# A change to a kernel

A Trainium2 kernel in raw Bass. Each change is traced through the code before it is run; then its result is given, and at the end why.

## The inputs

From the reference program:

~~~python
D_MODEL = 1024
BATCH = 1
SEQ = 512
DEPTH = 2
DEC_BATCH = 8
DEC_SEQ = 4
PAST_LEN = 1024
PAGE_SIZE = 128
HEAD_DIM = 64
N_HEADS_A = 8
N_KV_A = 2
KV_REP = N_HEADS_A // N_KV_A
WINDOW = 128
ROT_DIM = HEAD_DIM // 4
ROPE_THETA = 500000.0
ATTN_SCALE = HEAD_DIM ** -0.5
NEG_INF = -1e30
N_HEADS_B = 4
DK_B = 128
DV_B = 128
HGRN_CHUNK = 64
N_B_LAYERS = (DEPTH + 1) // 2
CONV_W = 31
N_KEYS = 128
N_EXPERTS = N_KEYS * N_KEYS
PEER_HEADS = 8
PEER_TOPK = 16
PEER_DKH = 128
PEER_BLOCK = 256
NORM_EPS = 1e-6
QA = N_HEADS_A * HEAD_DIM
KVA = N_KV_A * HEAD_DIM
QB = N_HEADS_B * DK_B
VB = N_HEADS_B * DV_B
IN0_SPLITS = (QA, QA + KVA, QA + 2 * KVA, QA + 2 * KVA + QB, QA + 2 * KVA + 2 * QB, QA + 2 * KVA + 2 * QB + VB)
IN0_WIDTH = QA + 2 * KVA + 2 * QB + 2 * VB
MIX0_WIDTH = QA + VB
kernel_name = 'hybrid_swa_hgrn2_conformer_peer_step'
_drawn_inputs = setup_inputs
def setup_inputs(seed: int = 0) -> dict:
    key = jax.random.key(seed)
    ks = jax.random.split(key, 26)
    f32 = jnp.float32
    nrm = lambda k, shape, scale: jax.random.normal(k, shape, f32) * scale
    return {
        'x_prompt': nrm(ks[0], (BATCH, SEQ, D_MODEL), 1.0),
        'x_sample': nrm(ks[1], (DEC_BATCH, DEC_SEQ, D_MODEL), 1.0),
        'cache_swa_k': nrm(ks[2], (DEC_BATCH, WINDOW, N_KV_A, HEAD_DIM), 1.0),
        'cache_swa_v': nrm(ks[3], (DEC_BATCH, WINDOW, N_KV_A, HEAD_DIM), 1.0),
        'state_hgrn': nrm(ks[4], (DEC_BATCH, N_HEADS_B, DK_B, DV_B), 0.5),
        'state_conv': nrm(ks[5], (DEC_BATCH, CONV_W - 1, D_MODEL), 0.5),
        'norm_mix_g': 1.0 + nrm(ks[6], (DEPTH, D_MODEL), 0.05),
        'norm_ffn_g': 1.0 + nrm(ks[7], (DEPTH, D_MODEL), 0.05),
        'w_in0': nrm(ks[8], (D_MODEL, IN0_WIDTH), D_MODEL ** -0.5),
        'attn_q_norm_g': 1.0 + nrm(ks[9], (HEAD_DIM,), 0.05),
        'attn_k_norm_g': 1.0 + nrm(ks[10], (HEAD_DIM,), 0.05),
        'attn_sinks': nrm(ks[11], (N_HEADS_A,), 0.5),
        'hgrn_lb': nrm(ks[12], (N_B_LAYERS + 1, QB), 0.5),
        'hgrn_o_norm_g': 1.0 + nrm(ks[13], (DV_B,), 0.05),
        'w_out0': nrm(ks[14], (MIX0_WIDTH, D_MODEL), MIX0_WIDTH ** -0.5),
        'conv_w_pw1': nrm(ks[15], (D_MODEL, 2 * D_MODEL), D_MODEL ** -0.5),
        'conv_b_pw1': nrm(ks[16], (2 * D_MODEL,), 0.02),
        'conv_w_dw': nrm(ks[17], (CONV_W, D_MODEL), CONV_W ** -0.5),
        'conv_b_dw': nrm(ks[18], (D_MODEL,), 0.02),
        'conv_ln_g': 1.0 + nrm(ks[19], (D_MODEL,), 0.05),
        'conv_ln_b': nrm(ks[20], (D_MODEL,), 0.02),
        'conv_w_pw2': nrm(ks[21], (D_MODEL, D_MODEL), D_MODEL ** -0.5),
        'peer_w_q': nrm(ks[22], (DEPTH, D_MODEL, PEER_HEADS * 2 * PEER_DKH), D_MODEL ** -0.5),
        'peer_keys': nrm(ks[23], (DEPTH, PEER_HEADS, 2, N_KEYS, PEER_DKH), PEER_DKH ** -0.5),
        'peer_u': nrm(ks[24], (DEPTH, N_EXPERTS, D_MODEL), D_MODEL ** -0.5),
        'peer_v': nrm(ks[25], (DEPTH, N_EXPERTS, D_MODEL), PEER_HEADS ** -0.5),
    }
def setup_inputs(seed=0):
    import zlib
    import numpy as np
    out = dict(_drawn_inputs(seed))
    spreads = {}
    factors = {'attn_sinks': 4.58, 'conv_b_pw1': 2.703, 'conv_ln_b': 3.026}
    for name, (base, spread) in spreads.items():
        noise = np.random.default_rng([zlib.crc32(name.encode()), seed]).standard_normal(out[name].shape)
        drawn = base * np.exp(spread * noise) if base else spread * noise
        out[name] = __import__('jax').numpy.asarray(drawn.astype(out[name].dtype))
    for name, factor in factors.items():
        out[name] = (out[name] * factor).astype(out[name].dtype)
    return out
~~~

## The kernel

This version passes the check below. Parts that the changes do not touch are left out, as marked.

~~~python
from contextlib import ExitStack
import concourse.bass as bass
from concourse import mybir
F32 = mybir.dt.float32
F32R = mybir.dt.float32r
U32 = mybir.dt.uint32
ALU = mybir.AluOpType
ACT = mybir.ActivationFunctionType
X = mybir.AxisListType.X
P = 128
D = 1024
KC = D // P
NP, NS, SB, ST = 512, 32, 8, 4
NT = NP + NS
# ... lines 15 to 20 left out
NBLK = NP // P
# ... lines 22 to 47 left out
AHEAD, FRONT = 48, 12
# ... lines 49 to 117 left out
CL = 32
DEC_AT = 19
CHUNKS = [(CL * c, CL) for c in range(NP // CL)] + [(NP + ST * b, ST) for b in range(SB)]
NPC = NP // CL
# ... lines 122 to 126 left out
PC = {}
_at = 0
for _n, _w in (("g_mix0", 8), ("g_ffn0", 8), ("g_mix1", 8), ("g_ffn1", 8), ("gq", 1), ("gk", 1), ("sink", 8),
               ("sinkd", 1), ("lb0", 4), ("lb1", 4), ("og", 1), ("b1", 16), ("wdw", 8 * CW), ("bdw", 8),
               ("lng", 8), ("lnb", 8)):
    PC[_n] = (_at, _w)
    _at += _w
NPAR = _at
CC = {"ident": (0, 128), "ones": (128, 128), "iota": (256, 128), "quad": (384, NS)}
NCON = 384 + NS
MC = {"blk": (0, 128), "rot": (128, 128), "band": (256, 256), "band0": (512, 256), "dec": (768, 132),
      "tri": (900, 128), "tri_s": (1028, NS), "rows": (1060, 8), "rows_s": (1068, 8),
      "cos": (1076, NT), "sin": (1076 + NT, NT)}
NMC = 1076 + 2 * NT
def build(nc, xT, stream, utab, vtab, params, consts, mconsts, reset, keysT, kcacheT, vcache, kvcache_n, state_h, convT,
          yT, kwin_p, vwin_p, hs_p, cb_p, kwin_s, vwin_s, hs_s, cb_s):
    ctx = ExitStack()
    with ctx:
        def sb(name, shape, dt=F32, where=ctx):
            return where.enter_context(nc.sbuf_tensor(name, shape, dt))
        def sem(name):
            return ctx.enter_context(nc.semaphore(name))
        xt = sb("xt", [P, KC, NT])
        hh = sb("hh", [P, KC, NT], F32R)
        hl = sb("hl", [P, KC, NT], F32R)
        raw_fix = [sb(f"raw{i}", [P, D]) for i in range(2)]
        par = sb("par", [P, NPAR])
        con = sb("con", [P, NCON])
        small = sb("small", [P, 64])
        root = sb("root", [P, NT])
        eps = small[:, 0:1]
        def pc(n, i=0, w=1):
            return par[:, PC[n][0] + i:PC[n][0] + i + w]
        def cc(n):
            return con[:, CC[n][0]:CC[n][0] + CC[n][1]]
        ident, ones, iota = cc("ident"), cc("ones"), cc("iota")
        with ExitStack() as z:
            ring = sb("ring", [P, SLOTS, 2, D], F32R, z)
            ring_hi, ring_lo = ring[:, :, 0, :], ring[:, :, 1, :]
        with ExitStack() as z:
            with ExitStack() as zz:
                sb("ring_in", [P, IN_SLOTS, 2, D], F32, zz)
            with ExitStack() as zz:
                hO = sb("hO", [P, 4, NT], F32, zz)
                am2 = sb("am2", [P, 2, 4, P], F32, zz)
            sb("ring_in_pad", [P, IN_SLOTS * 2 * D], F32, z)
            hT1 = sb("hT1", [P, 4, NT], F32, z)
            hK = sb("hK", [P, 4, NT], F32, z)
# ... lines 175 to 181 stand in the diff
            stage = sb("stage", [P, NKEY, 64], F32, z)
        zone = sb("zone", [P, SLOTS * 2 * D])
        with ExitStack() as z:
            gates = sb("gates", [P, 16, NT], F32, z)
            hf_mix = gates[:, 0:8, :]
            zq = sb("zq", [P, 5, NT], F32, z)
            krp = sb("krp", [P, P + NT], F32, z)
            krz = sb("krz", [P, 2, P + NT], F32, z)
            vT = sb("vT", [P, NT], F32, z)
            with ExitStack() as zz:
                qbd = sb("qbd", [P, SB, 2, 4, ST], F32, zz)
                pdN = sb("pdN", [ST, 2, P], F32, zz)
            vtok = sb("vtok", [P, NBLK + 1, P], F32, z)
            with ExitStack() as zz:
                pdT = sb("pdT", [P, 2, P], F32, zz)
            kvo = sb("kvo", [P, 3, P], F32, z)
            mc = sb("mc", [P, NMC], F32, z)
            with ExitStack() as zz:
                kcat = sb("kcat", [P, SB, WIN + ST], F32, zz)
                vcat = sb("vcat", [P, SB, P], F32, zz)
            scr = sb("scr", [P, 4, NT], F32, z)
            scr1 = scr[:, :, :].rearrange("p a n -> p (a n)")
            st8 = sb("st8", [P, 2, 16], F32, z)
        t1 = hT1[:, :, :].rearrange("p h n -> p (h n)")
        km = [t1[:, 512 * i:512 * i + 512].rearrange("p (h f) -> p h f", h=4) for i in range(2)]
        vt = [t1[:, 1024 + 512 * i:1536 + 512 * i].rearrange("p (h f) -> p h f", h=4) for i in range(2)]
        am = [am2[:, i, :, :] for i in range(2)]
        sqz = [scr[:, 0, :], scr[:, 1, :]]
        rt, rt2 = scr[:, 2, :], scr[:, 3, :]
        sm = [scr1[:, 512 * i:512 * i + 512].rearrange("p (g k) -> p g k", g=2) for i in range(2)]
        pT = [scr1[:, 1024 + 512 * i:1536 + 512 * i].rearrange("p (a q) -> p a q", a=4) for i in range(2)]
        Sb = [scr1[:, o:o + 512].rearrange("p (h v) -> p h v", h=4) for o in (0, 1536)]
# ... lines 214 to 219 stand in the diff
        with ExitStack() as z:
            with ExitStack() as zz:
                hf_peer = sb("hf_peer", [P, KC, NT], F32, zz)
            with ExitStack() as zz:
                oh2 = sb("oh2", [P, 2, 8, P], F32, zz)
                oh1 = sb("oh1", [P, 2, 8, P], F32, zz)
            sb("ohpad", [P, KC * NT], F32, z)
            with ExitStack() as zz:
                keys = sb("keys", [P, 16, P], F32, zz)
                qh = sb("qh", [P, 2, NT], F32, zz)
                sc2 = sb("sc2", [P, 4, P], F32, zz)
            with ExitStack() as zz:
                ga = sb("ga", [P, ASLOT, ND], F32, zz)
                pick = sb("pick", [P, 3, 16, NCAND], F32, zz)
            sb("keypad", [P, 16 * P + 2 * NT + 5 * P], F32, z)
            sv = sb("sv", [P, NTILE, 16, 16], F32, z)
            si = sb("si", [P, NTILE, 16, 16], U32, z)
            sif = sb("sif", [P, 16, 16], F32, z)
            cand = sb("cand", [P, 8, NCAND], F32, z)
            cand2 = sb("cand2", [P, 8, NCAND], F32, z)
            cidx = sb("cidx", [P, 8, NCAND], F32, z)
            fv = sb("fv", [P, 8, 16], F32, z)
            fi = sb("fi", [P, 8, 16], U32, z)
            pos = sb("pos", [P, 8, 16], F32, z)
            eidx = sb("eidx", [P, 8, 16], F32, z)
            r16 = sb("r16", [P, 8, 16], F32, z)
            r8 = sb("r8", [P, 2, 8], F32, z)
            sel = sb("sel", [P, 3, 8, 16], F32, z)
            slT = sb("slT", [P, 2, 4, P], F32, z)
            dist = sb("dist", [P, ACT_OH, P], F32, z)
        with ExitStack() as z:
            wh = sb("wh", [P, WSLOT, ND], F32R, z)
            wl = sb("wl", [P, WSLOT, ND], F32R, z)
            gt = sb("gt", [P, GSLOT, ND], F32, z)
            sb("gapad", [P, KC * NT + ASLOT * ND - 2 * WSLOT * ND - GSLOT * ND], F32, z)
            with ExitStack() as zz:
                rows = sb("rows", [P, ROW_SLOTS, D], F32, zz)
            with ExitStack() as zz:
                ysb = sb("ysb", [P, NDB, D], F32, zz)
            sb("rowpad", [P, ROW_SLOTS * D], F32, z)
            gv = sb("gv", [P, ASLOT, ND], F32, z)
            acc = {b: sb(f"acc{b}", [P, D], F32, z) for b in LONE}
            av = {b: sb(f"av{b}", [P, P], F32, z) for b in LONE}
            wv = {b: sb(f"wv{b}", [P, P], F32, z) for b in LONE}
            at_lone = 14700
            sb("lonepad", [P, at_lone - KC * NT - ROW_SLOTS * D - 2 * ASLOT * ND - 2048 - 4 * P], F32, z)
            htok = {b: sb(f"htok{b}", [P, D], F32, z) for b in LONE}
            gidx = {b: sb(f"gidx{b}", [P, P if b == 3 else ROWS4], U32, z) for b in LONE}
# ... lines 268 to 270 left out
        with ExitStack() as z:
            up = sb("up", [P, KC, CW - 1 + NP], F32, z)
            us = sb("us", [P, KC, SB, CW - 1 + ST], F32, z)
            cv = sb("cv", [P, KC, NT], F32, z)
            with ExitStack() as zz:
                diag = sb("diag", [P, NDIAG, P], F32, zz)
            hf_conv = sb("hf_conv", [P, KC, NT], F32, z)
            sg = sb("sg", [P, 2, NT], F32, z)
            wprod = sb("wprod", [P, 2, SB, ST, CW], F32, z)
        sb("arena", [P, 19800])
        psum = [ctx.enter_context(nc.psum_tensor(f"bank{i}", [P, 2, 512], F32)) for i in range(4)]
        PA, PB = psum[0:2], psum[2:4]
# ... lines 283 to 306 left out
        s_hi = sem("hi_ready")
# ... lines 308 to 434 left out
        s_oc = sem("chunk_out_done")
        s_oce = sem("tile_out_evacuated")
        s_kv = sem("chunk_kv_done")
        s_S = sem("state_updated")
        s_sl = [sem(f"sample_state_loaded{i}") for i in range(4)]
        s_so = [sem(f"sample_state_stored{i}") for i in range(4)]
# ... lines 441 to 479 left out
        def wait_x(eng, n, k):
# ... lines 481 to 483 left out
            elif n == 1:
                eng.wait_ge(s_res, k + 1)
            elif n == 2:
# ... lines 487 to 497 left out
        def _(pe):
# ... lines 499 to 535 left out
            def kv_tokens():
                pe.wait_ge(s_qr, 5)
                pe.wait_ge(s_ev, 6)
                for b in range(NBLK):
                    T.transpose(PB[0][:, 0, b * P:(b + 1) * P], vT[:, b * P:(b + 1) * P], ident)
                T.transpose(PB[0][:, 1, 0:P], krp[:, NP:NP + P], ident)
                T.transpose(PB[0][0:NS, 1, P:2 * P], krp[:, P + NP:P + NT], ident)
                T.transpose(PB[0][0:NS, 1, 2 * P:3 * P], vT[:, NP:NT], ident).then_inc(s_vt, 1)
# ... lines 544 to 574 left out
            def decode_scores():
                pe.wait_ge(s_dq, 1)
                pe.wait_ge(s_oe, 16)
                for b in range(SB):
                    m = T.transpose(PB[1][0:ST, b // 4, (b % 4) * P:(b % 4 + 1) * P],
                                    vT[:, NP + ST * b:NP + ST * b + ST], ident)
                m.then_inc(s_dvt, 1)
                for b in range(SB):
                    m = T.matmul(PB[0][32 * (b % 4):32 * (b % 4) + 32, b // 4, 0:WIN + ST],
# ... lines 584 to 586 left out
            def decode_transpose():
# ... lines 588 to 591 left out
                for c in range(2):
                    m = T.transpose(PB[1][0:ST, 0, (2 + c) * P:(3 + c) * P], pd[:, c, WIN:WIN + ST], ident)
                m.then_inc(s_dt, 1)
            def decode_values():
                pe.wait_ge(s_dpt, 1)
                for b in range(SB):
# ... lines 598 to 600 left out
                    m = T.matmul(PB[1][:, 1, 32 * b:32 * b + 32], vnew[:, b, :], pdN[:, b // 4, q],
# ... lines 602 to 638 left out
            def chunk_out(s):
                off, C = CHUNKS[s]
                tb = TILE_OF[s]
                b = s - NPC
                st = Sb[s % 2] if b < 0 else Ssm[b % 4]
                if b >= 0:
                    pe.wait_ge(s_sl[b % 4], 16 * (b // 4 + 1))
# ... lines 646 to 651 left out
                m.then_inc(s_oc, 1)
            def head_sum(i, h):
                a, b = HPART[i]
                e = 4 * i + h
                pe.wait_ge(s_hsq, e + 1)
                if e >= 2:
                    pe.wait_ge(s_hr, e - 1)
                T.matmul(PA[1][:, h % 2, 0:b - a], ones, hK[:, h, a:b], start=True, stop=True)\
                    .then_inc(s_hs, 1)
# ... lines 661 to 763 left out
                    m = T.matmul(PB[1][:, 0, NS * k:NS * k + NS], acc[4][:, k * P:(k + 1) * P], cc("quad"),
                                 start=True, stop=True)
                m.then_inc(s_yt, 1)
                pe.wait_ge(s_yev, 2 * (l + 1))
                pe.wait_ge(s_ydv, l + 1)
                for k in range(KC):
                    out = y_bank(k)
                    if k == KC - 1:
                        pe.wait_ge(s_ya, (KC + 1) * l + 1)
                    for c in range(NDB):
                        T.transpose(out[:, c * P:(c + 1) * P], ysb[:, c, k * P:(k + 1) * P], ident)
                    T.transpose(out[:, 3 * P:4 * P], acc[3][:, k * P:(k + 1) * P], ident).then_inc(s_yt, 1)
            norm(0)
            for m in range(N_IN):
                if m >= 2:
                    pe.wait_ge(s_ev, m - 1)
                proj(T_IN + m, m == 0, "n0")
                if m == 0:
                    pe.wait_ge(s_mc, 16)
                if 1 <= m <= 5:
                    qk_sum(m - 1)
                if 2 <= m <= 6:
                    qk_rot(m - 2)
                if m == 7:
                    kv_tokens()
                if m >= 8:
                    for u in (2 * (m - 8), 2 * (m - 8) + 1):
                        if u < 16:
                            scores(u)
                        if 0 <= u - 2 < 16:
                            p_transpose(u - 2)
                        if 0 <= u - 3 < 16:
                            pv(u - 3)
                if m == DEC_AT:
                    decode_scores()
                if m == DEC_AT + 1:
                    decode_transpose()
            decode_values()
            pe.wait_ge(s_ev, N_IN)
            pe.wait_ge(s_h, 1)
            pe.wait_ge(s_dend, 2)
            tile_scores(0)
            chunk_kv(0)
            for s in range(NCH):
                b = TILE_OF[s]
                if s == FIRST[b] + 2 and b + 1 < NTILE:
                    tile_scores(b + 1)
                if s + 1 < NCH:
                    chunk_kv(s + 1)
# ... lines 813 to 820 stand in the diff
                if i >= 2:
                    pe.wait_ge(s_res, i - 1)
                proj(T_OUT + i, i == 0, "mix")
            norm(1)
            retrieval(0)
            lone_tokens(0)
            experts(0)
            norm(2)
            for i in range(16):
                if i >= 2:
                    if i % 2 == 0:
                        pe.wait_ge(s_u, 3 * (i // 2))
                    else:
                        pe.wait_ge(s_sg, i // 2)
                proj(T_PW1 + i, i == 0, "n2")
            for n, k in enumerate(CONV_PE):
                pe.wait_ge(s_u, 3 * (k + 1))
                for i in range(CW):
                    d = CW * n + i
                    pe.wait_ge(s_dg, d + 1)
                    T.matmul(PCV[n][:, 0, 0:NP], diag[:, d % NDIAG, :], up[:, k, i:i + NP],
                             start=(i == 0), stop=(i == CW - 1)).then_inc(s_dgu, 1)
            for k in CONV_PE:
                pe.wait_ge(s_cvp[k], 1)
            pe.wait_ge(s_cvs, 1)
            order = (0, 1, 2, 3, 6, 7, 4, 5)
            for k in order:
                pe.wait_ge(s_cvp[k], 1)
                for a in range(2):
                    m = T.matmul(PB[0][:, a, 0:HALF], ones, cv[:, k, a * HALF:(a + 1) * HALF],
                                 start=(k == order[0]), stop=(k == order[-1]))
            m.then_inc(s_ms, 1)
            for k in range(KC):
                pe.wait_ge(s_csq, k + 1)
                for a in range(2):
                    m = T.matmul(PB[1][:, a, 0:HALF], ones, hf_conv[:, k, a * HALF:(a + 1) * HALF],
                                 start=(k == 0), stop=(k == KC - 1))
            m.then_inc(s_vs, 1)
            for i in range(KC):
                if i >= 2:
                    pe.wait_ge(s_res, 8 + i - 1)
                proj(T_PW2 + i, i == 0, "ln")
            norm(3)
            retrieval(1)
            lone_tokens(1)
            experts(1)
        @block.scalar
        def _(act):
# ... lines 869 to 943 left out
            def experts(l):
                t0, b_e = T_EXP[l], NKEY * l
                def gelu(e):
# ... lines 947 to 950 left out
                    elif e >= ASLOT or l:
                        act.wait_ge(s_asp[e % ASLOT], 16 * ((AHEAD // ASLOT) * l + n))
                    A.activation(ga[:, e % ASLOT, :], PB[1][:, (e + 1) % 2, 0:ND], ACT.Gelu).then_inc(s_ga, 1)
                def gated_hi(v):
# ... lines 955 to 958 left out
                    src = gv if e < AHEAD else ga
                    A.activation(wh[:, v % WSLOT, :], src[:, e % ASLOT, :], ACT.Copy).then_inc(s_wh, 1)
# ... lines 961 to 1025 left out
            act.dma_start(kwin_s[:, 0:WIN - ST, :], kvcache_n[0, :, ST:WIN, :]).then_inc(s_out, 16)
            act.dma_start(vwin_s[:, 0:WIN - ST, :], kvcache_n[1, :, ST:WIN, :]).then_inc(s_out, 16)
# ... lines 1028 to 1032 left out
            for m in range(N_IN):
# ... lines 1034 to 1041 left out
                elif m == 5:
                    evac(m, vT[:, :])
                elif m < 10:
# ... lines 1045 to 1047 left out
                elif m < 18:
# ... lines 1049 to 1059 left out
                if m == 7:
# ... lines 1061 to 1071 left out
                    act.dma_start(kwin_s[:, WIN - ST:WIN, :], kvo[0:NS, 1, :]).then_inc(s_out, 16)
                    act.dma_start(vwin_s[:, WIN - ST:WIN, :], kvo[0:NS, 2, :]).then_inc(s_out, 16)
# ... lines 1074 to 1088 left out
                if m == 16:
                    act.wait_ge(s_ha, 3)
                    A.activation(hT1[:, :, :], gates[:, 0:4, :], ACT.Exp).then_inc(s_ha, 1)
                    ch.done(A.activation(
                        hD[:, :, 0:NPC], gates[:, 0:4, 0:NP].rearrange("p h (c t) -> p h c t", t=CL)[:, :, :, CL - 1],
                        ACT.Exp))
                    A.activation(hD[:, :, NPC:NCH],
                                 gates[:, 0:4, NP:NT].rearrange("p h (c t) -> p h c t", t=ST)[:, :, :, ST - 1],
# ... lines 1097 to 1100 left out
                if m == DEC_AT:
                    act.wait_ge(s_dvt, 1)
                    A.activation(vnew[:, :, :], PB[1][0:ST, :, :].rearrange("p a (b f) -> p (a b) f", b=4), ACT.Copy)\
# ... lines 1104 to 1109 left out
                if m == DEC_AT + 1:
# ... lines 1111 to 1115 left out
                    A.activation(pdN[:, :, :], PB[1][0:ST, 0, 2 * P:4 * P].rearrange("p (c q) -> p c q", c=2),
# ... lines 1117 to 1122 left out
                    .then_inc(s_dend, 1)
            act.wait_ge(s_used, N_IN)
            def tile_out(b):
                R = ROWS[b]
                act.wait_ge(s_oc, END[b])
                A.activation(hO[:, :, b * P:b * P + R],
                             PB[0][:, b % 2, :].rearrange("p (h t) -> p h t", h=4)[:, :, 0:R], ACT.Copy)\
                    .then_inc(s_oce, 1)
            def squares(i):
                a, b = HPART[i]
                act.wait_ge(s_oce, NBLK + i)
                for h in range(4):
                    A.activation(hK[:, h, a:b], hO[:, h, a:b], ACT.Square).then_inc(s_hsq, 1)
            def head_root(i, h):
                a, b = HPART[i]
                act.wait_ge(s_hs, 4 * i + h + 1)
                A.activation(hQ1[:, h, a:b], PA[1][:, h % 2, 0:b - a], ACT.Sqrt, bias=eps, scale=1.0 / P)\
                    .then_inc(s_hr, 1)
            for s in range(NCH):
                b, c = TILE_OF[s], s - FIRST[TILE_OF[s]]
                R = ROWS[b]
                if c == 0:
                    act.wait_ge(s_tr, b + 1)
                    if b >= 2:
                        act.wait_ge(s_oc, END[b - 2])
                    A.activation(vt[b % 2][0:R, :, :],
                                 PA[b % 2][0:R, 1, :].rearrange("p (h f) -> p h f", h=4), ACT.Copy)\
                        .then_inc(s_vtile, 1)
                if s >= 2:
                    act.wait_ge(s_kv, s - 1)
                A.activation(km[s % 2][0:R, :, :], PA[b % 2][0:R, 0, :].rearrange("p (h f) -> p h f", h=4),
                             ACT.Copy, scale=mcc("rows" if b < NBLK else "rows_s")[0:R, c:c + 1])\
                    .then_inc(s_km, 1)
                if s == 0:
                    act.wait_ge(s_dend, 2)
                if 1 <= s <= 4:
                    A.activation(hh[:, s - 1, :], zq[:, s - 1, :], ACT.Copy).then_inc(s_hh, 1)
                if s == 6:
                    hi(T_OUT)
                if c == 1 and b >= 1:
                    tile_out(b - 1)
                if c == 1 and b == NBLK:
                    squares(0)
                if s - NPC >= 4:
                    head_root(0, s - NPC - 4)
            tile_out(NTILE - 1)
            squares(1)
            for h in range(4):
                head_root(1, h)
# ... lines 1172 to 1177 stand in the diff
                act.wait_ge(s_mixf, 4 + h + 1)
                A.activation(hh[:, 4 + h, :], hO[:, h, :], ACT.Copy).then_inc(s_hh, 1)
            act.wait_ge(s_hl, 16)
            for i in range(3, N_OUT):
                hi(T_OUT + i)
            for t in range(T_WQ[0], T_WQ[0] + LOOK):
                hi(t)
            retrieval(0)
            experts(0)
            for t in range(T_PW1, T_PW1 + LOOK):
                hi(t)
            norm(2)
            for i in range(16):
                if T_PW1 + LOOK + i < T_PW2 + 2:
                    hi(T_PW1 + LOOK + i)
                if i % 2:
                    m = i // 2
                    act.wait_ge(s_used, T_PW1 + i + 1)
                    if m >= 2:
                        act.wait_ge(s_u, 3 * (m - 1))
                    A.activation(tok2(sg[:, m % 2, :]), both(PA[(T_PW1 + i) % 2]), ACT.Sigmoid,
                                 bias=pc("b1", 8 + m)).then_inc(s_sg, 1)
                if i == 7 or i == 15:
                    for d in (range(0, NDIAG) if i == 7 else range(NDIAG, CW * len(CONV_PE))):
                        if d >= NDIAG:
                            act.wait_ge(s_dgu, d - NDIAG + 1)
                        A.activation(diag[:, d % NDIAG, :], ident, ACT.Copy,
                                     scale=pc("wdw", CW * CONV_PE[d // CW] + d % CW)).then_inc(s_dg, 1)
            for n, k in enumerate(CONV_PE):
                act.wait_ge(s_dgu, CW * (n + 1))
                A.activation(cv[:, k, 0:NP], PCV[n][:, 0, 0:NP], ACT.Identity, bias=pc("bdw", k))\
                    .then_inc(s_cvp[k], 1)
            act.wait_ge(s_u, 24)
            act.dma_start(cb_p.rearrange("(k p) n -> p k n", p=P), up[:, :, NP:NP + CW - 1]).then_inc(s_out, 16)
            for k in range(KC):
                act.dma_start(cb_s[k * P:(k + 1) * P], us[:, k, :, ST:ST + CW - 1]).then_inc(s_out, 16)
            for k in range(KC):
                act.wait_ge(s_cen, k + 1)
                A.activation(hf_conv[:, k, :], cv[:, k, :], ACT.Square).then_inc(s_csq, 1)
            act.wait_ge(s_vs, 1)
            A.activation(tok2(root[:, :]), both(PB[1]), ACT.Sqrt, bias=eps, scale=1.0 / D).then_inc(s_cr, 1)
            for k in range(KC):
                act.wait_ge(s_ln, k + 1)
                A.activation(cv[:, k, :], cv[:, k, :], ACT.Silu, bias=pc("lnb", k)).then_inc(s_si, 1)
                if k:
                    act.wait_ge(s_si, k)
                    A.activation(hh[:, k - 1, :], cv[:, k - 1, :], ACT.Copy).then_inc(s_hh, 1)
            act.wait_ge(s_si, KC)
            A.activation(hh[:, KC - 1, :], cv[:, KC - 1, :], ACT.Copy).then_inc(s_hh, 1)
# ... lines 1227 to 1237 left out
        def _(dve):
# ... lines 1239 to 1248 left out
            def lo_parts(src, event, k0=0):
                for k, a in enumerate(src):
# ... lines 1251 to 1275 left out
            def retrieval(l):
                norm(1 if l == 0 else 3)
                for q in range(N_WQ + 1):
                    if q < N_WQ:
                        dve.wait_ge(s_sc, N_WQ * l + q + 1)
                        src = [PB[q % 2][:, 0, n * P:(n + 1) * P] for n in range(NBLK)]
                        val = [sv[:, n, q, :] for n in range(NBLK)]
                        idx = [si[:, n, q, :] for n in range(NBLK)]
                    else:
                        src = [PB[0][:, 1, u * P:(u + 1) * P] for u in range(4)]
# ... lines 1286 to 1288 left out
                    for n in range(4):
                        ch.done(V.max(val[n][:, 0:8], src[n]))
                    ch.sync()
                    for n in range(4):
                        ch.done(V.max_index(idx[n][:, 0:8], val[n][:, 0:8], src[n]))
                    for n in range(4):
                        m = V.match_replace(out=tmp[n], in_to_replace=val[n][:, 0:8], in_values=src[n],
# ... lines 1296 to 1307 left out
            def select(l, i, part):
# ... lines 1309 to 1329 left out
                elif part == 1:
                    for h in range(H):
                        ch.done(V.max(fv[:, h, 0:8], cand[:, h, :]))
                elif part == 2:
# ... lines 1334 to 1337 left out
                elif part == 3:
                    for h in range(H):
                        ch.done(V.max(fv[:, h, 8:16], cand2[:, h, :]))
                elif part == 4:
# ... lines 1342 to 1349 left out
                elif part == 5:
                    ch.done(V.tensor_copy(pos[:, 0:H, :], fi[:, 0:H, :]))
                elif part in (6, 9, 12):
# ... lines 1353 to 1360 left out
                elif part in (7, 10, 13):
# ... lines 1362 to 1408 left out
            def experts(l):
# ... lines 1410 to 1414 left out
                def gate(v):
                    e = V_ORDER[v]
                    src = gv if e < AHEAD else ga
# ... lines 1418 to 1422 left out
                    V.tensor_tensor(src[:, e % ASLOT, :], src[:, e % ASLOT, :], gt[:, v % GSLOT, :], ALU.mult)\
                        .then_inc(s_w, 1)
                def gated_lo(v):
                    e = V_ORDER[v]
                    src = gv if e < AHEAD else ga
                    dve.wait_ge(s_wh, b_e + v + 1)
                    V.tensor_tensor(wl[:, v % WSLOT, :], src[:, e % ASLOT, :], wh[:, v % WSLOT, :].bitcast(F32),
                                    ALU.subtract).then_inc(s_wl, 1)
                def row(i):
# ... lines 1432 to 1444 left out
                    elif j == 0:
# ... lines 1446 to 1495 left out
            V.memset(krp[:, 0:P], 0.0).then_inc(s_pad, 1)
# ... lines 1497 to 1507 left out
            for m in range(1, 7):
# ... lines 1509 to 1514 left out
                if m >= 2:
# ... lines 1516 to 1519 left out
                    out = zq[:, j, :] if j < 4 else krp[:, P:P + NT]
                    V.tensor_tensor(out, zq[:, j, :], rt2, ALU.add).then_inc(s_qr, 1)
            dve.wait_ge(s_qr, 5)
            for g in range(2):
                r = slice(64 * g, 64 * g + 64)
                V.tensor_copy(krz[r, g, P:P + NT], krp[r, P:P + NT]).then_inc(s_pad, 1)
            def views(a, i=None):
                out = []
                for h in range(4):
                    for lo, hi_, C in ((0, NP, CL), (NP, NT, ST)):
# ... lines 1530 to 1536 left out
            def hgrn_part(u):
# ... lines 1538 to 1543 left out
                elif u == 5:
# ... lines 1545 to 1551 left out
                elif u == 6:
                    for h in range(4):
                        ch.done(V.tensor_scalar(hK[:, h, :], hK[:, h, :], oml[:, h:h + 1], None, ALU.mult))
                elif u == 8:
# ... lines 1556 to 1559 left out
                elif u == 9:
                    for h in range(2, 4):
                        ch.done(V.tensor_tensor_scan(gates[:, h, :], resm, hT1[:, h, :], 0.0, ALU.mult, ALU.add))
                elif u == 10:
# ... lines 1564 to 1566 left out
                elif u == 11:
                    ch.sync()
                    V.tensor_scalar(hT1[:, :, :], hT1[:, :, :], -80.0, 80.0, ALU.max, ALU.min).then_inc(s_hd, 1)
                elif u == 14:
# ... lines 1571 to 1573 left out
                elif u == 15:
# ... lines 1575 to 1594 left out
            ch.done(V.tensor_copy(kcat[:, :, WIN:WIN + ST], krp[:, P + NP:P + NT].rearrange("p (b t) -> p b t", b=SB)))
            for g in range(2):
                r = slice(64 * g, 64 * g + 64)
                for j in range(4):
                    ch.done(V.tensor_copy(qbd[r, :, g, j, :], zq[r, j, NP:NT].rearrange("p (b t) -> p b t", b=SB)))
            ch.sync()
            V.memset(small[:, 2:3], 0.0).then_inc(s_dq, 1)
            dve.wait_ge(s_ds, 1)
            ch.step(V.scalar_tensor_tensor(out=pd[:, :, :], in0=PB[0][:, :, 0:WIN + ST], scalar=SCALE,
                                           in1=mcc("dec").unsqueeze(1).to_broadcast([P, 2, WIN + ST]),
                                           op0=ALU.mult, op1=ALU.add))
            st = st8[:, 0, :]
            ch.step(V.tensor_reduce(st[:, 0:2], pd[:, :, :], X, ALU.max))
            ch.step(V.tensor_scalar(st[:, 0:2], st[:, 0:2], pc("sinkd"), None, ALU.max))
            ch.step(V.tensor_scalar(st[:, 2:4], st[:, 0:2], -1.0, None, ALU.mult))
            V.tensor_scalar(st[:, 4:6], st[:, 2:4], pc("sinkd"), None, ALU.add).then_inc(s_dnm, 1)
            dve.wait_ge(s_de, 1)
            ch.step(V.tensor_tensor(st[:, 10:12], st[:, 6:8], st[:, 8:10], ALU.add))
            ch.step(V.reciprocal(st[:, 12:14], st[:, 10:12]))
            ch.step(V.tensor_scalar(pd[:, 0, :], pd[:, 0, :], st[:, 12:13], None, ALU.mult))
            V.tensor_scalar(pd[:, 1, :], pd[:, 1, :], st[:, 13:14], None, ALU.mult).then_inc(s_dp, 1)
            dve.wait_ge(s_ha, 6)
            ch.step(V.tensor_tensor(hK[:, :, :], hK[:, :, :], hT1[:, :, :], ALU.mult))
            dve.wait_ge(s_used, N_IN)
            for a in am:
                ch.done(V.memset(a, 0.0))
            ch.sync()
            dve.wait_ge(s_do, 1)
            V.memset(Sb[0], 0.0).then_inc(s_S, 1)
            V.memset(small[:, 4:5], 0.0).then_inc(s_h, 1)
            def mask(b):
                R = ROWS[b]
                dve.wait_ge(s_at, b + 1)
                if b >= 2:
                    dve.wait_ge(s_oc, FIRST[b - 2] + 1)
                if b == NBLK:
                    ch.step(V.memset(am[b % 2][0:R, :, 0:R], 0.0))
                tri = mcc("tri" if b < NBLK else "tri_s")[0:R, :].bitcast(U32)
                V.copy_predicated(am[b % 2][0:R, :, 0:R], tri.unsqueeze(1).to_broadcast([R, 4, R]),
                                  PB[0][0:R, b % 2, :].rearrange("p (h t) -> p h t", h=4)[:, :, 0:R])\
                    .then_inc(s_am, 1)
            def head_norm(i, h):
                a, b = HPART[i]
                root_h, out = hQ1[:, h, a:b], hO[:, h, a:b]
                dve.wait_ge(s_hr, 4 * i + h + 1)
                ch.step(V.reciprocal(root_h, root_h))
                ch.step(V.scalar_tensor_tensor(out=out, in0=out, scalar=pc("og"), in1=root_h,
                                               op0=ALU.mult, op1=ALU.mult))
                V.tensor_tensor(out, out, gates[:, 8 + h, a:b], ALU.mult).then_inc(s_mixf, 1)
            mask(0)
            for s in range(1, NCH + 1):
                if s >= 1:
                    q = s - 1
# ... lines 1648 to 1657 stand in the diff
                        m = V.scalar_tensor_tensor(out=dst[:, h, :], in0=src[:, h, :], scalar=hD[:, h, q:q + 1],
                                                   in1=PB[1][:, q % 2, h * P:(h + 1) * P],
                                                   op0=ALU.mult, op1=ALU.add)
                    m.then_inc(s_S, 1)
                    if 4 <= q < 8:
                        lo_parts([zq[:, q - 4, :]], "mix", q - 4)
                    if q < NPC and q == FIRST[TILE_OF[q]] + 2:
                        mask(TILE_OF[q] + 1)
                    if bq >= 4:
                        head_norm(0, bq - 4)
            for h in range(4):
                head_norm(1, h)
            lo_parts([hO[:, h, :] for h in range(4)], "mix", 4)
            def residual(t0, base):
                for i in range(KC):
                    dve.wait_ge(s_used, t0 + i + 1)
                    V.tensor_tensor(tok2(xt[:, i, :]), tok2(xt[:, i, :]), both(PA[(t0 + i) % 2]), ALU.add)\
                        .then_inc(s_res, 1)
            residual(T_OUT, 0)
            retrieval(0)
            experts(0)
            norm(2)
            ch.done(V.memset(up[:, :, 0:CW - 1], 0.0))
            dve.wait_ge(s_conv, 16 * KC)
            def glu(m):
                dve.wait_ge(s_used, T_PW1 + 2 * m + 1)
                dve.wait_ge(s_sg, m + 1)
                pa = PA[T_PW1 % 2]
                for o, i0, i1 in ((up[:, m, CW - 1:CW - 1 + HALF], pa[:, 0, 0:HALF], sg[:, m % 2, 0:HALF]),
                                  (up[:, m, CW - 1 + HALF:CW - 1 + NP], pa[:, 1, 0:NP - HALF],
                                   sg[:, m % 2, HALF:NP]),
                                  (us[:, m, :, CW - 1:CW - 1 + ST],
                                   pa[:, 1, NP - HALF:HALF].rearrange("p (b t) -> p b t", b=SB),
                                   sg[:, m % 2, NP:NT].rearrange("p (b t) -> p b t", b=SB))):
                    V.scalar_tensor_tensor(out=o, in0=i0, scalar=pc("b1", m), in1=i1,
                                           op0=ALU.add, op1=ALU.mult).then_inc(s_u, 1)
            def sample_taps():
                w = par[:, PC["wdw"][0]:PC["wdw"][0] + KC * CW].rearrange("p (k i) -> p k i", i=CW)
                dve.wait_ge(s_u, 3 * KC)
                for k in range(0, KC, 2):
                    ch.sync()
                    for t in range(ST):
                        ch.done(V.tensor_tensor(wprod[:, :, :, t, :], us[:, k:k + 2, :, t:t + CW],
                                                w[:, k:k + 2, :].unsqueeze(2).to_broadcast([P, 2, SB, CW]), ALU.mult))
                    ch.sync()
                    ch.done(V.tensor_reduce(cv[:, k:k + 2, NP:NT], wprod.rearrange("p k b t i -> p k (b t) i"),
                                            X, ALU.add))
                ch.sync()
# ... lines 1706 to 1740 left out
            ch.step(V.tensor_scalar(tok2(sg[:, 0, :]), both(PB[0]), 1.0 / D, None, ALU.mult))
            for k in range(KC):
                V.tensor_tensor(cv[:, k, :], cv[:, k, :], sg[:, 0, :], ALU.subtract).then_inc(s_cen, 1)
            dve.wait_ge(s_cr, 1)
            ch.step(V.reciprocal(root[:, :], root[:, :]))
            for k in range(KC):
                V.scalar_tensor_tensor(out=cv[:, k, :], in0=cv[:, k, :], scalar=pc("lng", k), in1=root[:, :],
                                       op0=ALU.mult, op1=ALU.mult).then_inc(s_ln, 1)
            lo_parts([cv[:, k, :] for k in range(KC)], "ln")
            residual(T_PW2, 8)
            retrieval(1)
            experts(1)
        @block.gpsimd
        def _(pool):
            def lo(t, slot, buf):
                pool.wait_ge(s_hi, t + 1)
                nc.gpsimd.tensor_tensor(ring_lo[:, slot, :], raw[buf][:], ring_hi[:, slot, :].bitcast(F32),
                                        ALU.subtract).then_inc(s_lo, 1)
            def lo_run(a, b):
                for t in range(a, b):
                    lo(t, ring_slot(t), raw_buffer(t))
            def gather_rows(l):
                for i in range(N_ROWS):
                    g = N_ROWS * l + i
                    b, is_v, j = row_of(i)
                    if i == 0:
                        pool.wait_ge(s_gi, 2 * (l + 1))
                        pool.wait_ge(s_gm, (ND // 8) * (l + 1))
                        pool.wait_ge(s_gs, (ND // 8) * (l + 1))
                    if i >= ROW_SLOTS:
                        pool.wait_ge(s_rd, g - ROW_SLOTS + 1)
                    nc.gpsimd.indirect_dma_start(
                        out=rows[:, g % ROW_SLOTS, :], out_offset=None, in_=vtab if is_v else utab,
                        in_offset=bass.IndirectOffsetOnAxis(ap=gidx[b][:, j:j + 1], axis=0))\
                        .then_inc(s_row[g % ROW_SLOTS], 16)
            lo_run(0, 10)
            pool.wait_ge(s_qr, 5)
            pool.dma_start(resm, reset).then_inc(s_reset, 16)
            lo_run(10, 20)
            pool.wait_ge(s_o, 16)
            pool.dma_start(kcat[:, :, 0:WIN], kcacheT).then_inc(s_dload, 16)
            pool.dma_start(vcat[:, :, :], vcache).then_inc(s_dload, 16)
            lo_run(20, N_IN)
            pool.wait_ge(s_do, 1)
            def load_state(b):
                pool.dma_start(Ssm[b % 4], state_h[b].rearrange("h k v -> k h v")).then_inc(s_sl[b % 4], 16)
            for b in range(4):
                load_state(b)
# ... lines 1789 to 1798 stand in the diff
            pool.wait_ge(s_hsp, 16)
            lo_run(T_OUT + 1, T_OUT + N_OUT)
            pool.wait_ge(s_res, 1)
            pool.dma_start(keys[:, :, :], keysT[0]).then_inc(s_keys, 16)
            lo_run(T_WQ[0], T_WQ[0] + N_WQ + 3)
            gather_rows(0)
            pool.wait_ge(s_wl, NKEY)
            pool.wait_ge(s_yt, KC + 1)
            pool.wait_ge(s_used, T_EXP[0] + N_EXP)
            for k in range(KC):
                pool.dma_start(us[:, k, :, 0:CW - 1], convT[k * P:(k + 1) * P]).then_inc(s_conv, 16)
            lo_run(T_PW1, T_PW2)
            for m in CONV_DVE[-2:]:
                pool.wait_ge(s_cvp[m], 1)
            lo_run(T_PW2, T_PW2 + KC)
            pool.wait_ge(s_res, 9)
            pool.wait_ge(s_out, 16 * 15)
            pool.dma_start(keys[:, :, :], keysT[1]).then_inc(s_keys, 16)
            lo_run(T_WQ[1], T_WQ[1] + N_WQ + 3)
            gather_rows(1)
_OUTS = [("yT", (D, NT)), ("kwin_p", (P, P)), ("vwin_p", (P, P)), ("s_p", (4, P, P)), ("cb_p", (D, CW - 1)),
         ("kwin_s", (SB, WIN, P)), ("vwin_s", (SB, WIN, P)), ("s_s", (SB, 4, P, P)), ("cb_s", (D, SB, CW - 1))]
def kernel(**inputs):
    import numpy as np
    import concourse.bacc as _bacc
    from concourse import mybir as _mybir
    from concourse.bass_utils import run_bass_kernel_spmd as _run
    i = {k: np.asarray(v) for k, v in inputs.items()}
    f32 = np.float32
    def chan(v, w=1):
        return v.reshape(-1, P).T
    def tiles(w):
        return w.reshape(KC, P, -1, P).transpose(2, 1, 0, 3).reshape(-1, P, D)
    order = [h for j in range(4) for h in (j, 4 + j)]
    w_in = i["w_in0"]
    q = w_in[:, 0:512].reshape(D, 8, HD)[:, order].reshape(D, 512)
    k, v = w_in[:, 512:640], w_in[:, 640:768]
    qb, fb, ib, gb = (w_in[:, 768 + 512 * n:768 + 512 * (n + 1)] for n in range(4))
    w_out = i["w_out0"]
    wo = np.concatenate([w_out[0:512].reshape(8, HD, D)[order].reshape(512, D), w_out[512:]], 0)
    pw1 = i["conv_w_pw1"].reshape(D, 2, KC, P).transpose(0, 2, 1, 3).reshape(D, 2 * D)
    parts = [tiles(x) for x in (q, k, v, fb, qb, gb, ib, wo, i["peer_w_q"][0])]
    def unit_tiles(l):
        return i["peer_u"][l].reshape(NKEY, P, KC, P).transpose(0, 3, 2, 1).reshape(NKEY, P, D)
    parts.append(unit_tiles(0))
    parts += [tiles(pw1), tiles(i["conv_w_pw2"]), tiles(i["peer_w_q"][1])]
    parts.append(unit_tiles(1))
    stream = np.concatenate(parts, 0)
    xT = np.concatenate([i["x_prompt"].reshape(NP, D), i["x_sample"].reshape(NS, D)], 0).T
# ... lines 1848 to 1858 left out
    put("sinkd", np.broadcast_to(i["attn_sinks"].reshape(1, 8, 1), (4, 8, ST)).reshape(P, 1))
# ... lines 1860 to 1879 left out
    dist = (WIN + r[:, None] % ST) - np.arange(WIN + ST)[None, :]
# ... lines 1881 to 1883 left out
    mcn[:NS, 1028:1060] = (rs[:, None] <= rs[None, :]) & (rs[:, None] // ST == rs[None, :] // ST)
    mcn[:, 1060:1068] = r[:, None] // CL == np.arange(8)[None, :]
    mcn[:, 1068:1076] = r[:, None] // ST == np.arange(8)[None, :]
    inv = (f32(500000.0) ** (-np.arange(0, 16, 2, dtype=f32) / f32(16))).astype(f32)
    posn = np.concatenate([np.arange(NP), np.tile(1024 + np.arange(ST), SB)]).astype(f32)
# ... lines 1889 to 1896 left out
    kc = i["cache_swa_k"].reshape(SB, WIN, P)
    vc = i["cache_swa_v"].reshape(SB, WIN, P)
# ... lines 1899 to 1916 left out
    return (y[:NP].reshape(1, NP, D), y[NP:].reshape(SB, ST, D),
            o["out_kwin_p"].reshape(1, WIN, 2, HD), o["out_vwin_p"].reshape(1, WIN, 2, HD),
            o["out_s_p"].reshape(1, 4, P, P), o["out_cb_p"].T.reshape(1, CW - 1, D),
            o["out_kwin_s"].reshape(SB, WIN, 2, HD), o["out_vwin_s"].reshape(SB, WIN, 2, HD),
            o["out_s_s"], o["out_cb_s"].transpose(1, 2, 0))
~~~

## The check

Each version is built for the chip and then run in the instruction-level simulator with its race detector on. The run must end, and the outputs must be finite and agree with the reference within bounds. A version can fail by a data race, a semaphore race, a deadlock, NaN or inf, wrong values, a read of memory that it has not written, or a refusal by the build. The simulator fills memory that was never written with NaN and refuses most reads of bytes that still belong to an earlier tile.

## Change 1, to the kernel above

~~~diff
--- before.py
+++ after.py
@@ -175,7 +175,9 @@
             hQ1 = sb("hQ1", [P, 4, NT], F32, z)
             hK1 = sb("hK1", [P, 4, NT], F32, z)
             hD = sb("hD", [P, 4, NCH], F32, z)
-            vnew = sb("vnew", [ST, SB, P], F32, z)
+            with ExitStack() as zz:
+                vnew = sb("vnew", [ST, SB, P], F32, zz)
+            state2 = sb("state2", [P, 2, 512], F32, z)
             pd = sb("pd", [P, 2, WIN + ST], F32, z)
         with ExitStack() as z:
             sb("ring_ahead", [P, AHEAD_SLOTS, 2, D], F32, z)
@@ -214,6 +216,8 @@
         krz1 = krz[:, :, :].rearrange("p g n -> p (g n)")
         Ssm = [a[:, o:o + 512].rearrange("p (h v) -> p h v", h=4)
                for a, o in ((scr1, 512), (scr1, 1024), (krz1, 0), (krz1, 512))]
+        Snew = [state2[:, 0, :].rearrange("p (h v) -> p h v", h=4), state2[:, 1, :].rearrange("p (h v) -> p h v", h=4),
+                vT[:, 0:512].rearrange("p (h v) -> p h v", h=4), krp[:, 0:512].rearrange("p (h v) -> p h v", h=4)]
         def mcc(n):
             return mc[:, MC[n][0]:MC[n][0] + MC[n][1]]
         resm = mcc("cos")
@@ -813,8 +817,8 @@
                 if s == FIRST[b]:
                     tile_out(b)
                 chunk_out(s)
-                if 3 <= s - NPC < 7:
-                    head_sum(0, s - NPC - 3)
+                if 2 <= s - NPC < 6:
+                    head_sum(0, s - NPC - 2)
             for h in range(4):
                 head_sum(1, h)
             for i in range(N_OUT):
@@ -1172,6 +1176,8 @@
             act.wait_ge(s_kv, NCH)
             act.wait_ge(s_at, NTILE)
             act.wait_ge(s_S, NCH + 1)
+            for i in range(2):
+                act.wait_ge(s_so[i], 16 * (SB // 4))
             for t in range(T_OUT + 1, T_OUT + 3):
                 hi(t)
             for h in range(4):
@@ -1648,10 +1654,14 @@
                     bq = q - NPC
                     dve.wait_ge(s_kv, q + 1)
                     src = Sb[q % 2] if bq < 0 else Ssm[bq % 4]
-                    dst = Sb[(q + 1) % 2] if bq < 0 else src
-                    if bq >= 0:
-                        dve.wait_ge(s_oc, q + 1)
-                    elif q >= 1:
+                    dst = Sb[(q + 1) % 2] if bq < 0 else Snew[bq % 4]
+                    if bq >= 4:
+                        dve.wait_ge(s_so[bq % 4], 16 * (bq // 4))
+                    elif bq >= 0:
+                        dve.wait_ge(s_sl[bq % 4], 16)
+                    if bq >= 4:
+                        dve.wait_ge(s_sl[bq % 4], 32)
+                    if bq < 0 and q >= 1:
                         dve.wait_ge(s_oc, q)
                         dve.wait_ge(s_S, q + 1)
                     for h in range(4):
@@ -1789,10 +1799,10 @@
             lo(T_OUT, ring_slot(T_OUT), raw_buffer(T_OUT))
             for b in range(SB):
                 pool.wait_ge(s_S, 2 + NPC + b)
-                pool.dma_start(hs_s[b].rearrange("h k v -> k h v"), Ssm[b % 4]).then_inc(s_so[b % 4], 16)
-                if 1 <= b <= SB - 4:
-                    pool.wait_ge(s_so[(b - 1) % 4], 16)
-                    load_state(b + 3)
+                if b + 4 < SB:
+                    pool.wait_ge(s_oc, NPC + b + 1)
+                    load_state(b + 4)
+                pool.dma_start(hs_s[b].rearrange("h k v -> k h v"), Snew[b % 4]).then_inc(s_so[b % 4], 16)
             pool.dma_start(hs_p.rearrange("h k v -> k h v"), Sb[NPC % 2]).then_inc(s_hsp, 16)
             for i in range(4):
                 pool.wait_ge(s_so[i], 16 * (SB // 4))
~~~

### Trace

1. Hunks in order.
 - `vnew` moves into an inner stack that closes, and `state2` `[P, 2, 512]` follows in zone `z`.
 - `Snew` names four buffers: two halves of `state2`, `vT[:, 0:512]`, `krp[:, 0:512]`.
 - On PE, `head_sum(0, h)` moves one chunk earlier, to s = 18..21 (PA[1], `s_hsq`, `s_hr`, `s_hs`).
 - On ACT, waits for `s_so[0]` and `s_so[1]` at 32 are added before `hi(T_OUT + 1)`.
 - On DVE, sample states go to `Snew`; `s_oc >= q + 1` is removed for samples, and `s_so` and `s_sl` waits are added.
 - On Pool, load b+4 is issued after `s_S` and `s_oc`, before store b, and the store reads `Snew`.

2. Space. `vnew` takes 8·128·4 = 4096 bytes per partition and `state2` takes 2·512·4 = 4096. `pd` keeps its address. Chunk counts are NPC = 16, SB = 8, NCH = 24.

3. Does `state2` overwrite live `vnew`? `vnew` is written by ACT at `DEC_AT` and read by `T.matmul(... vnew[:, b, :] ...)` in `decode_values`. DVE passes `dve.wait_ge(s_do, 1)` before its loop. The exact increment of `s_do` is left out, but the loads into `krz1` and `Sb[0]`'s memset use it as the end of decode attention. The first `state2` write is at q = 16, after `s_kv >= 17`; `chunk_kv` comes after `decode_values` on PE, and matmuls complete in program order. `s_kv` alone therefore orders it.

4. Are `vT` and `krp` dead at q = 18 and 19? Their printed PE readers are `kv_tokens` and `decode_scores`, both before the chunk loop, so `s_kv` covers them. The DVE readers of `krp` are the `krz` and `kcat` copies; `kcat` reads columns from P+NP = 640 on, outside 0:512. The `krz` copies increment `s_pad`, ahead of the score work. The window outputs do not leave from these tensors. `Ssm[2]` and `Ssm[3]` lie in `krz1`, a separate tensor. No printed line reads either afterwards.

5. Could ring tiles overwrite `state2` while it lives? One slot is 2048 words. After the `ring_in` pad come four tensors of 2176 words and `hD` of 96, so `state2` starts at word 8800, inside the fifth following slot (8192..10239), at offsets 608..1631. That slot also holds `hD` at 512..607. `hi(T_OUT)` runs at s = 6 while `hD` is needed until q = 23, so T_OUT's slot cannot be this one in a correct kernel. The later tiles start with `T_OUT + 1`, where ACT now waits for both `state2` stores at 32. Pool's own `lo` for those tiles follows waits on all four `s_so`. Closed.

6. DVE and Pool handoff, first trip: q = 16, bq = 0. DVE waits `s_kv >= 17` and `s_sl[0] >= 16`, reads `Ssm[0]`, writes `Snew[0]`, and raises `s_S` to 18. Pool b = 0 waits `s_S >= 18`, then `s_oc >= 17` (chunk 16 has read `Ssm[0]`), then loads state 4 there and stores `Snew[0]`. The DVE read and the PE read are both ahead of the overwrite. Middle trip: bq = 4 waits `s_so[0] >= 16` (store 0 landed) and `s_sl[0] >= 32` (load 4 landed). Last trip: bq = 7 waits `s_so[3] >= 16` and `s_sl[3] >= 32`; Pool b = 7 waits `s_S >= 25`, issues no load, and stores. Final counts are 32 each, matching `16 * (SB // 4)`.

7. Can other increments meet these waits? Store b+4 increments `s_so[b]` only after `s_S` of chunk b+4, which DVE signals after its wait for 16. Load b+4 is issued after both DVE and PE passed `s_sl >= 16`. At most one DMA per semaphore is in flight, which avoids the partial-count hazard that the Trainium skill's DMA page describes for a semaphore shared by two DMAs.

8. What did the removed `s_oc >= q + 1` carry? Pool's overwrite of `Ssm` now has its own `s_oc`. ACT's `s_S >= NCH + 1` formerly implied that all chunk reads were done; ACT still runs `tile_out(NTILE - 1)`, with `s_oc >= END[4]` = 24, first. DVE's `head_norm` follows `s_hr`, raised by ACT after `s_hs`. `mask` has its own `s_oc` wait. The prompt branch keeps `s_oc >= q` and `s_S >= q + 1` for q = 1..15.

9. `head_sum` earlier: is its data ready, and its bank free? At s = 18 PE waits `s_hsq >= 1`, raised by `squares(0)` in ACT's s = 17 trip, after `tile_out(3)`. ACT's last `PA[1]` tile reads are tile 3's, s = 12..15, ahead of that. Tile 4 uses `PA[0]`. The two halves of `PA[1]` alternate, and h = 2 waits `s_hr >= 1`.

10. Cycle? PE s = 20 needs `s_hr >= 1`: ACT's s = 20 trip, where km(20) needs `s_kv >= 19` and the root needs `s_hs >= 1` from PE s = 18. Before that, PE's `chunk_kv(21)` needs km(21), after that root, which is already satisfiable. PE s = 21 needs `s_hr >= 2`, from ACT s = 21, needing `s_hs >= 2` of PE s = 19. DVE q = 20 needs store 0 and load 4, which need `s_S` 18 and `s_oc` 17. Pool b = 3 needs `s_oc >= 20`, from chunk 19, whose load went out in the prologue. No wait points backwards.

11. After the loop, may retrieval reuse the arena under `vT` and `krp` before stores 6 and 7 land? ACT waits only for `s_so[0]` and `s_so[1]`. Pool waits for all four before `lo_run(T_OUT + 1, ...)`, so the residuals for i >= 1 depend on it, and retrieval follows all residuals. `keys` is loaded later still on Pool. Hidden raw-buffer definitions cannot be checked, and no printed line places one here.

12. Operands: the `scalar_tensor_tensor` keeps PSUM as its one `in1`, with fp32 SBUF output of 512 columns sliced by head, which stays legal. The riskiest new access is the reuse of `Snew[2]` and `Snew[3]` in `vT` and `krp`; it is closed by `dve.wait_ge(s_kv, q + 1)` on entry and Pool's four `s_so` waits on exit. The forecast is a pass.

Verdict before the run: it passes the check (chance of passing: 87 in 100).

### Result

The version passed the check. It also gave the right result on a Trainium2 chip.

## Why change 1 passed

A near version failed with a data race:

~~~text
RaceCondition: Single-core race (core 0)
WRITE(ring) without proper synchronization with prior op READ(state2) that updates sample_state_stored0 to 32, but this WRITE only waited on sample_state_stored0 >= 16. The prior op is SDMA packets on SWDGE queue 0 (qPoolDynamic) engines 0,1,2,3,4,5,6,7,8,9,10,11,12,13,14,15 (#15 on engine 0).
Prior Instruction I-33942 :  PL DMACopy wait:S[state_updated]>=22 out=[dt.float32@out_s_s_set+262144:[[128, 128], [16384, 4], [1, 128]]] in=[dt.float32@state2_set:[[1024, 128], [128, 4], [1, 128]]] queue=qPoolDynamic mode=Copy oob_is_err=True cce_op=AluOpType.bypass single_packet=False ant_dge_precooked=False  update:S[sample_state_stored0]+=16
[cut]
~~~

From that version to this one:

~~~diff
--- before.py
+++ after.py
@@ -1177,4 +1177,6 @@
             act.wait_ge(s_at, NTILE)
             act.wait_ge(s_S, NCH + 1)
+            for i in range(2):
+                act.wait_ge(s_so[i], 16 * (SB // 4))
             for t in range(T_OUT + 1, T_OUT + 3):
                 hi(t)
~~~

The weak point is `state2`. It takes the bytes of the closed `vnew`, words 8800 to 9823 after the `ring_in` pad, inside a later ring slot. Sample stores 0, 1, 4 and 5 now read it by DMA, so a ring write must wait until those stores have completed.

`act.wait_ge(s_S, NCH + 1)` does not show that. `s_S` reaches 25 when DVE finishes q = 23, and behind it lie only DVE's waits `s_so[bq % 4] >= 16` at bq = 4..7, for stores 0 to 3. Store 4 is issued on `s_S >= 22`, which is 2 + 16 + 4, and may still be reading.

The near run shows exactly this. Its store writes at offset 262144 = 4 · 65536, so b = 4, reads `state2` and raises `sample_state_stored0` to 32, while the ring write had waited only for 16. The writer's instruction is cut from the message; it is likely ACT's `hi(T_OUT + 1)` or the next. The only differing lines are ACT's waits at `16 * (SB // 4)` = 32 for i = 0 and 1, the two semaphores of the stores from `state2`. A race through `Snew[1]` alone is not run.

The deciding rule comes from the message and the DMA page: completion is known from the full semaphore count. Before the change the stores read `Ssm`, which lies in `scr1` and `krz1`, outside the ring's zone.

The trace in hindsight. The forecast was right. Step 5 decided it: it placed `state2` inside a ring slot, at offsets 608..1631, and named ACT's waits at 32. Step 5 argued T_OUT's slot only from `hD` and "in a correct kernel", since `ring_slot` is left out. Step 3's `s_do` increment, the tile bounds `END` in step 8 and the raw buffers in step 11 are likewise left out. The pass settles these for the simulator, and the chip run also gave the right result. Step 8 described `s_S >= NCH + 1` only by what it implied for chunk reads; it did not spell out that it covers stores 0 to 3 but not stores 4 and 5, the last two from `state2`.

To carry over. When a DMA store's source moves into bytes that a ring later reuses, check that each engine writing the ring comes after the completion of every store that reads those bytes, for example by waiting for each store's full completion count, itself or through a signal that another engine raises after such a wait; a semaphore from the compute that filled the source does not cover the store.
